# A change to a kernel

A Trainium2 kernel in raw Bass. Each change is traced through the code before it is run; then its result is given, and at the end why.

## The inputs

From the reference program:

~~~python
D_MODEL = 1024
BATCH = 1
SEQ = 256
DEPTH = 2
N_MIXERS = 2
N_HEADS = 16
HEAD_DIM = D_MODEL // N_HEADS
Q_BLOCK = 128
CONV_WIDTH = 3
D_FF = 4 * D_MODEL
PLE_DIM = 256
N_ATTN = (DEPTH + 1) // 2
N_CONV = DEPTH // 2
RMS_EPS = 1e-6
NEG_INF = -1e30
CHUNK = 64
N_A_LAYERS = DEPTH // 2
N_B_LAYERS = DEPTH - N_A_LAYERS
RWKV_HEAD = 64
RWKV_HEADS = D_MODEL // RWKV_HEAD
DECAY_LORA = 64
A_LORA = 64
GATE_LORA = 160
LNX_EPS = 64e-5
DA_HEAD_DIM = 64
DA_HEADS = D_MODEL // (2 * DA_HEAD_DIM)
DA_V_DIM = 2 * DA_HEAD_DIM
ROPE_DIM = DA_HEAD_DIM // 4
ROPE_THETA = 500000.0
SUBLN_EPS = 1e-5
D_FF_2 = ((8 * D_MODEL + 3 * 256 - 1) // (3 * 256)) * 256
NORM_EPS = 1e-6
_drawn_inputs = setup_inputs
def setup_inputs(seed=0):
    out = dict(first_inputs(seed))
    for name, value in second_inputs(seed + 1).items():
        if name != "x":
            out[name + "_2"] = value
    return out
def setup_inputs(seed=0):
    import zlib
    import numpy as np
    out = dict(_drawn_inputs(seed))
    spreads = {}
    factors = {'g_mix_2': 6.025,
     'g_ffn_2': 40.462,
     'rw_w1_2': 24.266,
     'rw_w2_2': 23.449,
     'rw_a0_2': 6.699,
     'rw_k_k_2': 123.078,
     'rw_k_a_2': 4.032,
     'rw_lnx_w_2': 200.0,
     'rw_lnx_b_2': 200.0,
     'kv_g_2': 200.0,
     'k_norm_g_2': 200.0,
     'da_q_norm_g_2': 200.0,
     'da_lam_q1_2': 4.24,
     'da_lam_k1_2': 3.249,
     'da_lam_q2_2': 46.01,
     'da_lam_k2_2': 8.0,
     'da_subln_g_2': 200.0,
     'rw_w0_2': 3.651}
    for name, (base, spread) in spreads.items():
        noise = np.random.default_rng([zlib.crc32(name.encode()), seed]).standard_normal(out[name].shape)
        drawn = base * np.exp(spread * noise) if base else spread * noise
        out[name] = __import__('jax').numpy.asarray(drawn.astype(out[name].dtype))
    for name, factor in factors.items():
        out[name] = (out[name] * factor).astype(out[name].dtype)
    return out
~~~

## The kernel

This version passes the check below. Parts that the changes do not touch are left out, as marked.

~~~python
import concourse.bass as bass
from concourse import mybir
import math
import numpy as np
F32 = mybir.dt.float32
F32R = mybir.dt.float32r
ALU = mybir.AluOpType
ACT = mybir.ActivationFunctionType
AX = mybir.AxisListType
D = 1024
S = 256
NH = 16
NCHUNK_LOG = 5
NEG = -1.0e30
EM05 = 0.6065306597126334
LAM_INIT = 0.8 - 0.6 * math.exp(-0.3)
C_ID = 0
C_M1T = 128
C_LV = 256
C_SUI = 896
C_BD = 1152
C_CM = 1280
C_DM = 1408
C_TRI = 1536
C_ONE = 1664
C_COS = 1792
C_SIN = 1808
C_N = 1824
# ... lines 29 to 51 left out
    def __init__(self, sem):
        self.sem, self.n, self.ops, self.seen = sem, 0, [], {}
    def wait(self, *toks):
        for t in toks:
            if t is None:
                continue
            if isinstance(t, list):
                self.wait(*t)
                continue
            sem, val = t
            if self.seen.get(sem.name, 0) < val:
                self.seen[sem.name] = val
                self.ops.append(lambda e, sem=sem, val=val: e.wait_ge(sem, val))
    def go(self, fn, *toks):
        self.wait(*toks)
        self.ops.append(fn)
    def do(self, fn, *toks):
        self.wait(*toks)
        self.n += 1
        self.ops.append(lambda e: fn(e).then_inc(self.sem, 1))
        return (self.sem, self.n)
    def play(self, e):
        for f in self.ops:
            f(e)
NSPLIT, NSTAGE, NPAR = 5, 5, 3
LOOK = NSPLIT - 1
# ... lines 78 to 85 left out
    pe, ve, ac, po, sp = ctx["engines"]
# ... lines 87 to 89 left out
        def _(e):
            sp.play(e)
        @block.gpsimd
        def _(e):
            po.play(e)
        @block.scalar
        def _(e):
            ac.play(e)
        @block.vector
        def _(e):
            ve.play(e)
        @block.tensor
        def _(e):
            pe.play(e)
def emit(nc, A, out, ctx, stop=None, dbg=None):
# ... lines 105 to 107 left out
    def at(name, where, shape, dt=F32):
        return nc.alloc_sbuf_tensor_at(name, shape, dt, offset=where)
    def place(nbytes):
        o = off[0]
        off[0] += (nbytes + 31) // 32 * 32
        assert off[0] <= end, (off[0], end)
        return o
    def sb(name, shape, dt=F32):
        n = 4
        for x in shape[1:]:
            n *= x
        return at(name, place(n), shape, dt)
    sem_n = [0]
    def sem(name):
        sem_n[0] += 1
        return nc.alloc_semaphore(name)
    PS = nc.alloc_psum_tensor("PS", [128, 4096], F32)
    def bank(b, lo=0, hi=512, p0=0, p1=128):
        return PS[p0:p1, b * 512 + lo:b * 512 + hi]
    pe, ve, ac, po, sp = (Eng(sem(f"s_{x}")) for x in ("pe", "ve", "ac", "po", "sp"))
    ctx["engines"] = (pe, ve, ac, po, sp)
    SH = [sb(f"SH{i}", [128, 1024], F32R) for i in range(NSPLIT)]
    SL = [sb(f"SL{i}", [128, 1024], F32R) for i in range(NSPLIT)]
    ST = [sb(f"ST{i}", [128, 1024]) for i in range(NSTAGE)]
    PR = [sb(f"PR{i}", [128, 1024]) for i in range(NPAR)]
    CC = sb("CC", [128, C_N])
    IDR = sb("IDR", [128, 128], F32R)
    CMR = sb("CMR", [128, 128], F32R)
    DMR = sb("DMR", [128, 128], F32R)
    X = sb("X", [128, 2, D])
    SM = sb("SM", [128, 736])
    SBT = sb("SBT", [128, S])
    DG = sb("DG", [128, 2, 128])
    ASZ = 8256
    arena = place(14 * ASZ)
    def ar(name, slot, shape, dt=F32, extra=0):
        return at(name, arena + slot * ASZ + extra, shape, dt)
    XS = [(ar(f"XH{i}", 2 * i, [128, 8, S], F32R), ar(f"XL{i}", 2 * i + 1, [128, 8, S], F32R)) for i in range(2)]
    ID = CC[:, 0:128]
    def small(lo, n=1):
        return SM[:, lo:lo + n]
# ... lines 149 to 151 left out
    def dma_once(dst, src, *toks, eng=None):
        s_misc[0] += 1
        s = sem(f"s_m{s_misc[0]}")
        (eng or sp).go(lambda e: e.dma_start(dst, src).then_inc(s, 16), *toks)
        return (s, 16)
# ... lines 157 to 159 left out
    def u(src, cols=1024, p0=0, p1=128, gain=None):
        units.append(([(p0, p1, cols, src)], p0, p1, cols))
        gains.append(gain)
    def rows(w, kb, c0, c1):
        return w[kb * 128:(kb + 1) * 128, c0:c1]
# ... lines 165 to 171 left out
    def mlp_units(i):
        def down(g):
            for k in range(8):
                u(rows(A["w_mlp_down"][i], g * 8 + k, 0, 1024))
        for g in range(4):
            for k in range(8):
                u(rows(A["w_mlp_up"][i], k, g * 1024, g * 1024 + 1024), gain=8 + 24 * i + k)
            if g:
                down(g - 1)
        down(3)
    def ple_units(i):
        for k in range(2):
            u(rows(A["w_ple_proj"][i], k, 0, 1024))
        for k in range(8):
            u(rows(A["w_ple_gate"][i], k, 0, 1024), gain=16 + 24 * i + k)
    FG = [512] * 5 + [256]
# ... lines 188 to 199 left out
        for _ in range(FG[-1] // 128):
# ... lines 201 to 240 left out
    def prow(src, n=1024):
        params.append((src, n))
# ... lines 243 to 255 left out
    def par_load():
        i = par_at[0]
        if i >= len(params):
            return
        par_at[0] += 1
        src, n = params[i]
        sp.go(lambda e: e.dma_start(PR[i % NPAR][:, 0:n], src.partition_broadcast(128)).then_inc(s_par[i % NPAR], 16),
              par_free.get(i - NPAR))
    def param():
        i = par_at[1]
        par_at[1] += 1
        assert i < par_at[0]
        return PR[i % NPAR], (s_par[i % NPAR], 16 * (i // NPAR + 1)), i
    def par_done(i, *toks):
        par_free[i] = list(toks)
        if par_at[0] == i + NPAR:
            par_load()
# ... lines 273 to 309 left out
        _, p0, p1, cols = units[i]
# ... lines 311 to 328 left out
    def take_group(n):
        i = n_used[0]
        n_used[0] += n
        while n_split[0] <= min(i + LOOK, len(units) - 1):
            unit_split()
        assert n_split[0] >= i + n
        return [(j, SH[j % NSPLIT], SL[j % NSPLIT]) for j in range(i, i + n)]
    def take():
        r = take_group(1)[0]
        pe.wait(split_tok[r[0]])
        return r
    def mm(o, l, r, start, stop, skip=True):
        pe.go(lambda e: e.matmul(o, l, r, start=start, stop=stop, skip_group_check=skip))
    def mm_t(o, l, r, start, stop, skip=True):
        return pe.do(lambda e: e.matmul(o, l, r, start=start, stop=stop, skip_group_check=skip))
    def mm3(o, l, r, start, stop):
        mm(o, l[0], r[0], start, False)
        mm(o, l[0], r[1], False, False)
        return mm_t(o, l[1], r[0], False, stop)
    def tr(o, i):
        pe.go(lambda e: e.transpose(o, i, ID))
    def tr_t(o, i):
        return pe.do(lambda e: e.transpose(o, i, ID))
    def kind_a(xs, kbs, banks, first=True, last=True, xt=None, end=False):
        tok = [None, None]
        kbs = list(kbs)
        groups = [[k] for k in kbs]
        if xt is not None and len(kbs) >= 3:
            groups = [kbs[0:3]] + [[k] for k in kbs[3:]]
        if end:
            cut = sum(len(g) for g in groups) - 3
            groups = [g for g in groups if g[-1] < kbs[0] + cut] + [kbs[cut:]]
        assert sum(len(g) for g in groups) == len(kbs)
        for g in groups:
            us = take_group(len(g))
            for m in range(2):
                if xt is not None and g is groups[0]:
                    pe.wait(xt[m])
                for k, (i, h, l) in zip(g, us):
                    pe.wait(split_tok[i])
                    for n in range(2):
                        ls = [x[:, k, m * 128:(m + 1) * 128] for x in xs]
                        rs = [x[:, n * 512:(n + 1) * 512] for x in (h, l)]
                        tok[m] = mm3(bank(banks[2 * m + n]), ls, rs, first and k == kbs[0], last and k == kbs[-1])
            for i, _, _ in us:
                pe_done[i] = tok[1]
        return tok
    def kind_b(xs, kbs, banks, nblk=8, first=True, last=True):
        for k in kbs:
            i, h, l = take()
            for f in range(nblk):
                o = bank(banks[f // 2], (f % 2) * 256, (f % 2) * 256 + 256)
                ls = [x[:, f * 128:(f + 1) * 128] for x in (h, l)]
                rs = [x[:, k, :] for x in xs]
                tok = mm3(o, ls, rs, first and k == kbs[0] and f % 2 == 0, last and k == kbs[-1] and f % 2 == 1)
            pe_done[i] = tok
        return tok
    t_x = [dma_once(X[:, m, :], A["x"][0][m * 128:m * 128 + 128, :]) for m in range(2)]
    t_id = dma_once(CC[:, 0:128], A["consts"][:, 0:128])
    GT = small(656, 80)
    t_gt = dma_once(GT, A["gains"])
    for _ in range(NSTAGE):
        unit_load()
    t_cc = dma_once(CC[:, 128:C_N], A["consts"][:, 128:C_N])
    BFO = small(600, 16)
    t_bf = dma_once(BFO, A["b_forget"][0].partition_broadcast(128))
    MH = small(639)
    t_mh = po.do(lambda e: e.memset(MH, -0.5))
    MHW = small(560, 32)
# ... lines 398 to 401 left out
    def rest_of_constants():
        for _ in range(NPAR):
            par_load()
        toks = [ve.do(lambda e, d=d, c=c: e.tensor_copy(d[:, :], CC[:, c:c + 128]), t_cc) for d, c in ((IDR, 0), (CMR, C_CM), (DMR, C_DM))]
        pe.wait(t_cc, toks)
        ve.wait(t_cc)
        po.wait(t_cc)
    bfree = {b: None for b in range(8)}
    xfree = [None, None]
    JK = ar("JK", 4, [128, 2, D])
    jk_free = [None]
    xtok = list(t_x)
    def rstd(dst, src, n, eps, *toks):
        w = dst.shape[-1]
        a = ve.do(lambda e: e.tensor_scalar(dst, src, 1.0 / n, eps, ALU.mult, ALU.add), *toks)
        return po.do(lambda e: e.tensor_tensor(dst, dst, MHW[:, 0:w], ALU.pow), a)
    def squares(src, m, dst, *toks):
        return ac.do(lambda e: e.activation(JK[:, m, :], src, ACT.Square, accum_out=dst), *toks, jk_free[0])
    def transpose_split(src, stok, m, banks, xs, outf=None, *toks):
        st = stok if isinstance(stok, tuple) and isinstance(stok[0], list) else (stok, stok)
        cs = slice(m * 128, m * 128 + 128)
        r = []
        for n in range(2):
            pe.wait(bfree[banks[n]], st[n])
            for b in range(4):
                t = tr_t(bank(banks[n], b * 128, b * 128 + 128), src[:, n * 512 + b * 128:n * 512 + b * 128 + 128])
            if outf is None:
                ps = bank(banks[n]).rearrange("p (b t) -> p b t", b=4)
                bs = slice(4 * n, 4 * n + 4)
                h = ac.do(lambda e, ps=ps, bs=bs: e.activation(xs[0][:, bs, cs], ps, ACT.Copy), t, *toks)
                l = ve.do(lambda e, ps=ps, bs=bs: e.tensor_tensor(xs[1][:, bs, cs], ps, xs[0][:, bs, cs].bitcast(F32), ALU.subtract), h, *toks)
                bfree[banks[n]] = l
                r += [h, l]
        if outf is not None:
            ps = PS[:, banks[0] * 512:banks[0] * 512 + 1024].rearrange("p (b t) -> p b t", b=8)
            assert banks[1] == banks[0] + 1
            r = outf(m, ps, t)
            bfree[banks[0]] = bfree[banks[1]] = r
        return r
    XN = ar("XN", 5, [128, 2, D])
    xn_free = [None, None]
    RT_ = small(500, 2)
# ... lines 444 to 464 left out
    def raw_t(base):
        r = [transpose_split(X[:, m, :], xparts[m], m, (base + 2 * m, base + 2 * m + 1), XS[0], None, xfree[0]) for m in range(2)]
        sq = [squares(X[:, m, :], m, small(500 + m), xtok[m], rt_free[0]) for m in range(2)]
        return r, rstd(RT_, RT_, D, 1e-6, sq)
    rt_free = [None]
    def row_scale(tok, b):
        a = [ve.do(lambda e, m=m: e.tensor_scalar(DG[:, m, :], ID, small(500 + m), None, ALU.mult), tok, sbt_free[0]) for m in range(2)]
        pe.wait(bfree[b], a)
        for m in range(2):
            t = mm_t(bank(b, m * 128, m * 128 + 128), CC[:, C_ONE:C_ONE + 128], DG[:, m, :], True, True)
        r = ve.do(lambda e: e.tensor_copy(SBT[:, :], bank(b, 0, 256)), t, sbt_free[0])
        bfree[b] = r
        return r
    sbt_free = [None]
    SQ = small(506, 4)
    S2, S4, RQ = small(510, 2), small(512, 2), small(514, 2)
    def powers(tok):
        a = ve.do(lambda e: e.tensor_tensor(S2, RT_, RT_, ALU.mult), tok)
        return ve.do(lambda e: e.tensor_tensor(S4, S2, S2, ALU.mult), a)
    def add_norm(p, banks, tok, src=None, pw=None):
        g, gt, gi = p
# ... lines 486 to 522 left out
    def wait_banks(bs):
        pe.wait(*[bfree[b] for b in bs])
    def debug(name, aps, toks):
        for dst, src in aps:
            t = dma_once(dst, src, *toks)
            finals.append(t)
        raise Stop
    finals = []
    ctx["finals"] = finals
    def attention(QT, KT, V, tq, tk, tv, diff, aug, ON, after=None):
        E = [ar(f"E{diff}{i}", 6, [128, 384], F32, 1536 * i) for i in range(4)]
        PT = [ar(f"PT{diff}{i}", 7, [128, 384], F32, 1536 * i) for i in range(3)]
        PC = [ar(f"PC{diff}{i}", *((7, [128, 384], F32, 1536 * (3 + i)) if i < 2 else (6, [128, 384], F32, 6144))) for i in range(3)]
        NM = small(0, 32)
        RS = small(32, 32)
        RI = small(64, 32)
        NL = small(96, 32)
# ... lines 540 to 542 left out
        MR = DMR if diff else CMR
        def scores(h):
# ... lines 545 to 547 left out
            wait_banks([b])
            pe.wait(tq, tk)
            for qb in range(2):
                n = 128 * (qb + 1)
# ... lines 552 to 556 left out
        def softmax(h):
            b = h % 4
            a = ve.do(lambda e: e.tensor_reduce(NM[:, 2 * h:2 * h + 1], bank(b, 0, 128), AX.X, ALU.max, negate=True), st[h])
            a = ve.do(lambda e: e.tensor_reduce(NM[:, 2 * h + 1:2 * h + 2], bank(b, 128, 384), AX.X, ALU.max, negate=True))
            for qb in range(2):
                c0, c1 = 128 * qb, 128 * qb + 128 * (qb + 1)
                x = ac.do(lambda e, c0=c0, c1=c1, qb=qb: e.activation(
                    E[h % 4][:, c0:c1], bank(b, c0, c1), ACT.Exp, bias=NM[:, 2 * h + qb:2 * h + qb + 1],
                    accum_out=RS[:, 2 * h + qb:2 * h + qb + 1]), a, efree.get(h % 4))
            bfree[b] = x
            ex[h] = x
# ... lines 568 to 667 left out
    FL = small(128, 32)
# ... lines 669 to 675 left out
    FE, FN = small(160, 32), small(192, 32)
    for m in range(2):
        a = ve.do(lambda e, m=m: e.tensor_tensor(FL[:, m * 16:m * 16 + 16], bank(m, 0, 16), BFO, ALU.add), t, t_bf)
        bfree[m] = a
# ... lines 680 to 686 left out
    kind_b(XS[0], range(3), (4, 5, 6, 7), last=False)
# ... lines 688 to 691 left out
    CF = ar("CF", 8, [16, 4, S])
    CR = ar("CR", 8, [16, 4, S], F32R, 4096)
    AQ = ar("AQ", 9, [4, 16, S], F32R)
    AK = ar("AK", 11, [4, 16, S], F32R)
    a = ve.do(lambda e: e.tensor_copy(CF[:, 0, :], bank(0, 0, 256, 0, 16)), t)
    bfree[0] = a
# ... lines 698 to 708 left out
    QT, KT = ar("QT0", 4, [128, 8, S]), ar("KT0", 5, [128, 8, S])
    V0 = ar("V0", 13, [128, 2, D])
    def evac_b(dst, banks, tok, scale, *toks):
        a = ac.do(lambda e: e.activation(dst[:, 0:4, :], PS[:, banks[0] * 512:banks[0] * 512 + 1024].rearrange("p (b t) -> p b t", b=4),
                                         ACT.Copy, scale=scale), tok, *toks)
        b = ve.do(lambda e: e.tensor_scalar(dst[:, 4:8, :], PS[:, banks[2] * 512:banks[2] * 512 + 1024].rearrange("p (b t) -> p b t", b=4),
                                            scale, None, ALU.mult), tok, *toks)
        for k in banks[0:2]:
            bfree[k] = a
        for k in banks[2:4]:
            bfree[k] = b
        return [a, b]
    def evac_a(dst, banks, tok, *toks, scaled=False):
        sc = small(500) if scaled else 1.0
        a = ac.do(lambda e: e.activation(dst[:, 0, :], PS[:, banks[0] * 512:banks[0] * 512 + 1024], ACT.Copy, scale=sc), tok[0], *toks)
        if scaled:
            b = ve.do(lambda e: e.tensor_scalar(dst[:, 1, :], PS[:, banks[2] * 512:banks[2] * 512 + 1024], small(501), None, ALU.mult), tok[1], *toks)
        else:
            b = ve.do(lambda e: e.tensor_copy(dst[:, 1, :], PS[:, banks[2] * 512:banks[2] * 512 + 1024]), tok[1], *toks)
        bfree[banks[0]] = bfree[banks[1]] = a
        bfree[banks[2]] = bfree[banks[3]] = b
        return [a, b]
    t = kind_b(XS[0], range(3, 8), (4, 5, 6, 7), first=False)
    tq = evac_b(QT, (4, 5, 6, 7), t, 0.125, xn_free, jk_free[0])
    wait_banks([0, 1, 2, 3])
    t = kind_b(XS[0], range(8), (0, 1, 2, 3))
    tk = evac_b(KT, (0, 1, 2, 3), t, 1.0, xn_free)
# ... lines 736 to 738 left out
    kind_a(XS[0], range(5), (4, 5, 6, 7), last=False)
    pe.wait(taug)
    next(heads)
    kind_a(XS[0], range(5, 6), (4, 5, 6, 7), first=False, last=False)
    next(heads)
    kind_a(XS[0], range(6, 7), (4, 5, 6, 7), first=False, last=False)
# ... lines 745 to 748 left out
    for _ in heads:
# ... lines 750 to 755 left out
    pe.wait([ro[j] for j in range(8)])
    t = kind_a(XS[0], range(8), (4, 5, 6, 7), end=True)
    xfree[0] = t[1]
# ... lines 759 to 761 left out
    HR = [ar(f"HR{i}", 6 + i, [128, 8, S]) for i in range(2)]
    HU = ar("HU", 8, [128, 8, S])
    HX = [(ar(f"HXH{i}", 9 + 2 * i, [128, 8, S], F32R), ar(f"HXL{i}", 10 + 2 * i, [128, 8, S], F32R)) for i in range(2)]
# ... lines 765 to 767 left out
    def mlp(layer, po_):
        xt, rt = raw_t(0)
        pw = powers(rt)
        PTT = ar(f"PTT{layer}", 13, [128, 2, S])
        PH = ar(f"PTH{layer}", 13, [128, 2, S], F32R, 2048)
        PL = ar(f"PTL{layer}", 13, [128, 2, S], F32R, 4096)
# ... lines 774 to 778 left out
        R = HR[0]
# ... lines 780 to 793 left out
        def down(g):
            wait_banks([4, 5, 6, 7] if g == 0 else [])
            pe.wait(hx[g])
            t = kind_a(HX[g % 2], range(8), (4, 5, 6, 7), first=g == 0, last=g == 3, end=g == 3)
            hx_free[g % 2] = t[1]
            return t
# ... lines 800 to 813 left out
    def ple(i, pp):
        SG, EE = ar(f"SG{i}", 6, [128, 2, D]), ar(f"EE{i}", 7, [128, 2, D])
# ... lines 816 to 819 left out
        xfree[0] = tg[1]
# ... lines 821 to 840 left out
    CG = ar("CG", 6, [128, 8, S])
    ZP = ar("ZP", 7, [128, 8, S])
    ZC = ar("ZC", 8, [128, 8, S])
    ZB = ar("ZB", 9, [128, 8, S])
# ... lines 845 to 858 left out
    for _ in range(2):
# ... lines 860 to 870 left out
    xfree[0] = t
# ... lines 872 to 885 left out
    xfree[1] = t[1]
# ... lines 887 to 895 left out
    HT = ar("HT", 6, [128, 8, S + 1])
    HH = ar("HH", 7, [128, 8, S])
    XI = ar("XI", 8, [128, 8, S])
    z0 = ve.do(lambda e: e.memset(HT[:, :, 0:1], 0.0), hr_free[0], xend)
    def to_ht(m, ps, t):
        cs = slice(1 + m * 128, 1 + m * 128 + 128)
        if m == 0:
            return ac.do(lambda e: e.activation(HT[:, :, cs], ps, ACT.Copy), t, hr_free[0], xend)
        return ve.do(lambda e: e.tensor_copy(HT[:, :, cs], ps), t, hr_free[0], xend)
# ... lines 905 to 908 left out
    XM = XS + [(ar("XH2", 9, [128, 8, S], F32R), ar("XL2", 10, [128, 8, S], F32R))]
# ... lines 910 to 923 left out
    SG, AG, GG = ar("SGR", 9, [128, 2, D]), ar("AGR", 10, [128, 2, D]), ar("GGR", 11, [128, 2, D])
    LH = ar("LH", 4, [128, 1, S], F32R)
    LL = ar("LL", 4, [128, 1, S], F32R, 1024)
    LF = ar("LF", 4, [128, 2, S], F32, 2048)
    GH = ar("GH", 4, [128, 1, S], F32R, 4096)
    GL = ar("GL", 4, [128, 1, S], F32R, 5120)
    GH2 = ar("GH2", 4, [128, 1, S], F32R, 6144)
    GL2 = ar("GL2", 4, [128, 1, S], F32R, 7168)
    KN = ar("KN", 12, [128, 2, D])
    KK = ar("KK", 13, [128, 2, D])
# ... lines 934 to 942 left out
    tk = kind_a(XM[0], range(5, 8), (0, 1, 2, 3), first=False)
    xfree[0] = tk[1]
# ... lines 945 to 950 left out
    xfree[1] = t1
    pe.wait(m4)
    for k in range(8):
        t2 = mm3(bank(5, 0, 256), [x[:, k * 128:k * 128 + 128] for x in (h, l)], [x[:, k, :] for x in XM[2]], k == 0, k == 7)
    pe_done[i] = t2
    ek = evac_a(KN, (0, 1, 2, 3), tk, xend)
    a = ac.do(lambda e: e.activation(LF[0:64, 0, :], bank(4, 0, 256, 0, 64), ACT.Tanh), t1, xend, jk_free[0])
    b = ac.do(lambda e: e.activation(LF[64:128, 0, :], bank(5, 0, 256, 64, 128), ACT.Copy), t2, xend)
    bfree[4], bfree[5] = a, b
    c = ac.do(lambda e: e.activation(LH[:, 0, :], LF[:, 0, :], ACT.Copy), a, b)
    dd = ve.do(lambda e: e.tensor_tensor(LL[:, 0, :], LF[:, 0, :], LH[:, 0, :].bitcast(F32), ALU.subtract), c, xend)
    lf_read = [c, dd]
# ... lines 963 to 965 left out
    for kk in range(2):
# ... lines 967 to 972 left out
        pe_done[i] = t
    xfree[0] = t
    m0 = mix(0, 1)
    for o, (hh_, ll_) in enumerate(((GH, GL), (GH2, GL2))):
        a = ac.do(lambda e, o=o: e.activation(LF[:, o, :], bank(6 + o, 0, 256), ACT.Sigmoid), t, lf_read)
        bfree[6 + o] = a
        b = ac.do(lambda e, o=o, hh_=hh_: e.activation(hh_[:, 0, :], LF[:, o, :], ACT.Copy), a, xend)
        c = ve.do(lambda e, o=o, hh_=hh_, ll_=ll_: e.tensor_tensor(ll_[:, 0, :], LF[:, o, :], hh_[:, 0, :].bitcast(F32), ALU.subtract), b, xend)
        gsp = [b, c]
# ... lines 982 to 985 left out
    for which in range(2):
# ... lines 987 to 990 left out
        for m in range(2):
# ... lines 992 to 994 left out
            tt.append(t)
        g, gt, gi = param()
        dst = (SG, AG)[which]
        for m in range(2):
            a = ve.do(lambda e, m=m, g=g, dst=dst, base=base: e.tensor_tensor(dst[:, m, :], PS[:, (base + 2 * m) * 512:(base + 2 * m) * 512 + 1024], g[:, :], ALU.add), tt[m], gt, t2)
            bfree[base + 2 * m] = bfree[base + 2 * m + 1] = a
            b = ac.do(lambda e, m=m, dst=dst: e.activation(dst[:, m, :], dst[:, m, :], ACT.Sigmoid), a)
        par_done(gi, a)
        if which == 0:
            t_sg = b
# ... lines 1005 to 1019 left out
    lora_done = tt[1]
    tgg = evac_a(GG, (0, 1, 2, 3), tt, xend)
    m3 = mix(3, 0)
    def bc32(x):
        return x.unsqueeze(2).to_broadcast([128, 32, 64])
    def hd(x):
        return x[:, :, :].rearrange("p m (h d) -> p (m h) d", d=64)
    kkp, kkt, kki = param()
    kap, kat, kai = param()
    NS = small(320, 32)
    TT = ar("TT", 4, [128, 2, D])
# ... lines 1031 to 1038 left out
    def cumsum(col):
        for b4 in range(4):
            m, n = b4 // 2, b4 % 2
            t = mm_t(bank(b4), CC[:, col:col + 128], SG[:, m, n * 512:n * 512 + 512], True, True)
        return t
    t = cumsum(C_SUI + 128)
    PI = ar("PI", 8, [128, 2, D])
    PP = ar("PP", 7, [128, 2, D])
    PX = ar("PX", 2, [128, 2, D])
    ps2 = PS[:, 0:2048].rearrange("p (m d) -> p m d", m=2)
    c = ve.do(lambda e: e.tensor_reduce(NS, hd(TT), AX.X, ALU.add), b)
    c = ve.do(lambda e: e.tensor_scalar(NS, NS, 1e-24, None, ALU.max), c)
    c = po.do(lambda e: e.tensor_tensor(NS, NS, MHW, ALU.pow), c)
    kind_a(XM[1], range(4, 5), (4, 5, 6, 7), first=False, last=False)
    t_pi = ac.do(lambda e: e.activation(PI[:, :, :], ps2, ACT.Exp, scale=EM05), t, m3)
    kind_a(XM[1], range(5, 6), (4, 5, 6, 7), first=False, last=False)
    t_pp = ac.do(lambda e: e.activation(PP[:, :, :], ps2, ACT.Exp, scale=-EM05), m3)
    for b4 in range(4):
        bfree[b4] = t_pp
    kind_a(XM[1], range(6, 7), (4, 5, 6, 7), first=False, last=False)
    t_kk = ve.do(lambda e: e.tensor_tensor(hd(KK), hd(KK), bc32(NS), ALU.mult), c)
    trr = kind_a(XM[1], range(7, 8), (4, 5, 6, 7), first=False)
    xfree[1] = trr[1]
    RN = ar("RN", 5, [128, 2, D])
    er = evac_a(RN, (4, 5, 6, 7), trr, xn_free)
    wait_banks([4, 5, 6, 7])
    pe.wait(m3)
# ... lines 1066 to 1071 left out
    t = cumsum(C_SUI)
    t_px = ac.do(lambda e: e.activation(PX[:, :, :], ps2, ACT.Exp, scale=-EM05), t, xfree[1])
    for b4 in range(4):
        bfree[b4] = t_px
# ... lines 1076 to 1080 left out
    PE_ = small(384, 32)
    t_pe = ve.do(lambda e: e.tensor_copy(PE_, bank(0, 0, 32)), t)
    bfree[0] = t_pe
    rkp, rkt, rki = param()
    BO = small(352, 32)
# ... lines 1086 to 1097 left out
    tvv = kind_a(XM[0], range(6, 8), (4, 5, 6, 7), first=False)
    xfree[0] = tvv[1]
    t_bo = ve.do(lambda e: e.tensor_reduce(BO, hd(TT), AX.X, ALU.add), a)
    VN = ar("VN", 6, [128, 2, D])
    ev = evac_a(VN, (4, 5, 6, 7), tvv, m3)
    nat_ready = [tb_, tk_, tr_, ta_]
    Ra, Aa, Ba, Ka = RN, KK, AG, KN
    allp = [t for t in (tvv[1], trr[1], t)]
    free_slots = {0: [0, 1, 2, 3], 1: [4, 7, 8, 9]}
    class Set:
        pass
    sets = []
    for s in range(2):
        Z_ = Set()
        Z_.s = s
        sl = free_slots[s]
        def cut(name, j, extra, shape):
            return ar(f"{name}_{s}", sl[j], shape, F32, extra)
# ... lines 1116 to 1133 left out
        sets.append(Z_)
    sui2 = CC[:, C_SUI:C_SUI + 256].unsqueeze(1).to_broadcast([128, 2, 256])
    y_tok = []
    def q4(x):
        return x.rearrange("p (q t) -> p q t", q=4)
    def head(p, z):
        _, b1, b2, _ = z.bk
# ... lines 1141 to 1146 left out
        for m in range(2):
            for x, src in enumerate((Aa, Ra, Ba, Ka)):
                t = tr_t(bank(z.bk[1 + m], x * 128, x * 128 + 128), src[:, m, pc])
            bfree[z.bk[1 + m]] = ac.do(lambda e, m=m: e.activation(flat[:, m, :], bank(z.bk[1 + m]), ACT.Copy), t, fr)
            tt.append(bfree[z.bk[1 + m]])
        bd = CC[:, C_BD:C_BD + 128].rearrange("p (c k) -> p c k", c=2).unsqueeze(1).to_broadcast([128, 2, 2, 64])
        z.bbs = []
        for m in range(2):
            for dst, src in ((z.BB, Ba), (z.KB, Ka)):
                s_ = src[:, m, pc].rearrange("p (h k) -> p h k", h=2).unsqueeze(2).to_broadcast([128, 2, 2, 64])
                o_ = dst[:, m, :, :].rearrange("p h (c k) -> p h c k", c=2)
                z.bbs.append(po.do(lambda e, s_=s_, o_=o_: e.tensor_tensor(o_, s_, bd, ALU.mult), nat_ready, fr))
        z.am = po.do(lambda e: e.tensor_copy(z.AM[:, :, 0:64].rearrange("p (m h) k -> p m h k", m=2),
                                             Aa[:, :, pc].rearrange("p m (h k) -> p m h k", h=2)), nat_ready, fr)
        yield
        pe.wait(tt)
        T4 = z.T4
        for x, dst in ((2, z.LG), (3, z.MG)):
# ... lines 1165 to 1172 left out
            if x == 2:
                z.lg = c
                def bc(col):
                    return CC[:, col:col + 128].unsqueeze(1).to_broadcast([128, 4, 128])
                c = ve.do(lambda e: e.tensor_tensor(z.XT[:, :, :], z.LG[:, :, 0:128], bc(C_M1T), ALU.mult), c, fr)
                z.xt = ve.do(lambda e: e.tensor_tensor(z.XT[:, :, :], z.XT[:, :, :], bc(C_ID), ALU.add), c)
            else:
                z.mg = c
            yield
        wait_banks([b1])
        pe.wait(z.xt)
        for q in range(4):
            t = tr_t(bank(b1, q * 128, q * 128 + 128), z.XT[:, q, :])
        z.xx = ac.do(lambda e: e.activation(z.XX[:, :, :], q4(bank(b1)), ACT.Copy), t, fr)
        bfree[b1] = z.xx
        wait_banks([b2])
        pe.wait(z.mg, ev)
        for m in range(2):
            for hl in range(2):
                q = 2 * m + hl
                h = 2 * p + hl
                t = mm_t(bank(b2, q * 64, q * 64 + 64), z.MG[:, q, 0:128], VN[:, m, h * 64:h * 64 + 64], True, True)
        z.mv = ac.do(lambda e: e.activation(z.AM[:, :, 64:128], q4(bank(b2, 0, 256)), ACT.Copy), t, fr)
        bfree[b2] = z.mv
        yield
    def solve(p, z):
        b0, b1, b2, b3 = z.bk
        xx, xt = z.xx, z.xt
        for n in range(5):
            wait_banks([b0])
            pe.wait(xx, z.lg)
            for q in range(4):
                t = mm_t(bank(b0, q * 128, q * 128 + 128), z.LG[:, q, 0:128], z.XX[:, q, :], True, True)
            lv = CC[:, C_LV + 128 * n:C_LV + 128 * n + 128].unsqueeze(1).to_broadcast([128, 4, 128])
            zt = ve.do(lambda e, lv=lv: e.tensor_tensor(z.Z[:, :, :], q4(bank(b0)), lv, ALU.mult), t, z.head_free)
            bfree[b0] = zt
            yield
            wait_banks([b2])
            pe.wait(zt, xt)
            if n < 4:
# ... lines 1213 to 1215 left out
                bfree[b2] = xx
                yield
                wait_banks([b1])
                pe.wait(xx)
                for q in range(4):
                    t = tr_t(bank(b1, q * 128, q * 128 + 128), z.XX[:, q, :])
                xt = ac.do(lambda e: e.activation(z.XT[:, :, :], q4(bank(b1)), ACT.Copy), t)
                bfree[b1] = xt
            else:
# ... lines 1225 to 1227 left out
                bfree[b2] = xt
                yield
        wait_banks([b0])
        pe.wait(xt, z.mv, z.am)
        for q in range(4):
            t = mm_t(bank(b0, q * 128, q * 128 + 128), z.XT[:, q, :], z.AM[:, q, :], True, True)
        wz = ac.do(lambda e: e.activation(z.WZ[:, :, :], q4(bank(b0)), ACT.Copy), t, z.head_free)
        bfree[b0] = wz
        yield
        wait_banks([b1, b2])
        pe.wait(wz, z.bbs)
# ... lines 1239 to 1245 left out
        bfree[b1] = qt
        ets = []
        for hl in range(2):
            r0 = 64 * hl
            idh = CC[r0:r0 + 64, r0:r0 + 64].unsqueeze(1).to_broadcast([64, 4, 64])
            ets.append(ve.do(lambda e, r0=r0, idh=idh: e.tensor_tensor(
                z.ET[r0:r0 + 64, :, r0:r0 + 64], bank(b2, 0, 256, r0, r0 + 64).rearrange("p (c k) -> p c k", c=4), idh, ALU.add),
                t2_, z.zero, z.tail_free))
        bfree[b2] = ets
# ... lines 1255 to 1273 left out
        z.head_free = [t, qt, ets]
        yield
    def tail(p, z):
        b0, _, _, b3 = z.bk
        pc = slice(p * 128, p * 128 + 128)
        tf, fr = z.tf, z.tail_free
        for c in range(3):
# ... lines 1281 to 1285 left out
            tb2 = ve.do(lambda e, c=c: e.tensor_tensor(z.TB[:, c, :].rearrange("p (h v) -> p h v", h=2),
                                                       z.TC[:, c, :].unsqueeze(1).to_broadcast([128, 2, 64]), bd2, ALU.mult), tc_, fr)
            yield
            pe.wait(tb2, z.qt)
            c1 = c + 1
# ... lines 1291 to 1293 left out
        bfree[b0] = tc_
        y = ac.do(lambda e: e.activation(Ra[:, :, pc], bank(b3, 0, 256).rearrange("p (m t) -> p m t", m=2), ACT.Copy), t)
        bfree[b3] = y
        z.tail_free = t
        y_tok.append(y)
    def run(gens):
        gens = list(gens)
        while gens:
            for g in list(gens):
                try:
                    next(g)
                except StopIteration:
                    gens.remove(g)
# ... lines 1307 to 1309 left out
    def finish(d, toks):
        def cols(x):
            return x[:, :, 256 * d:256 * d + 256].rearrange("p m (h v) -> p m h v", v=64)
        def row(x):
            return x[:, 256 * d:256 * d + 256].unsqueeze(1).to_broadcast([128, 2, 256])
        def st(base):
            return small(base, 32).rearrange("p (m h) -> p m h", m=2)[:, :, 4 * d:4 * d + 4]
        def b64(x):
            return x.unsqueeze(3).to_broadcast([128, 2, 4, 64])
        y, y2 = cols(Ra), Ra[:, :, 256 * d:256 * d + 256]
        yq = KK[:, :, 256 * d:256 * d + 256]
        mu, vr, bo = st(416), st(448), st(352)
        bv = po.do(lambda e: e.tensor_tensor(cols(VN), cols(VN), b64(bo), ALU.mult), toks, t_bo)
        a = ve.do(lambda e: e.tensor_reduce(mu, y, AX.X, ALU.add), toks)
        yield
        a = ve.do(lambda e: e.tensor_scalar(mu, mu, 1.0 / 64, None, ALU.mult), a)
        yield
        a = ve.do(lambda e: e.tensor_tensor(y, y, b64(mu), ALU.subtract), a)
        yield
        b = ac.do(lambda e: e.activation(yq, y2, ACT.Square), a)
        c = ve.do(lambda e: e.tensor_reduce(vr, cols(KK), AX.X, ALU.add), b)
        yield
        c = ve.do(lambda e: e.tensor_scalar(vr, vr, 1.0 / 64, 64e-5, ALU.mult, ALU.add), c)
        mh = MHW[:, 0:8].rearrange("p (m h) -> p m h", m=2)
        c = po.do(lambda e: e.tensor_tensor(vr, vr, mh, ALU.pow), c)
        yield
        c = ve.do(lambda e: e.tensor_tensor(y, y, b64(vr), ALU.mult), c)
        yield
        c = ve.do(lambda e: e.tensor_tensor(y2, y2, row(lw), ALU.mult), c, lwt)
        yield
        c = ve.do(lambda e: e.tensor_tensor(y2, y2, row(lb), ALU.add), c, lbt)
        yield
        c = ve.do(lambda e: e.tensor_tensor(y2, y2, VN[:, :, 256 * d:256 * d + 256], ALU.add), c, bv)
        yield
        y_res[d // 2].append(ve.do(lambda e: e.tensor_tensor(y2, y2, GG[:, :, 256 * d:256 * d + 256], ALU.mult), c, tgg))
    run([head(0, sets[0]), head(1, sets[1])])
# ... lines 1346 to 1353 left out
    if stop == "scan":
        debug("x", [(dbg, Ra[:, :, :])], y_tok)
    res = [transpose_split(Ra[:, m, :], ([y_res[0]], [y_res[1]]), m, (2 * m, 2 * m + 1), XS[0], None, scan_done) for m in range(2)]
    q = res[1]
    xn_free[0] = xn_free[1] = q
    jk_free[0] = scan_done
    wait_banks([4, 5, 6, 7])
    t = kind_a(XS[0], range(8), (4, 5, 6, 7), xt=res, end=True)
    xfree[0] = xfree[1] = t[1]
    def add_plain(banks, tok, scaled=False):
        for m in range(2):
            d_ = []
            for n in range(2):
                x_, o_ = X[:, m, n * 512:n * 512 + 512], bank(banks[2 * m + n])
                if scaled:
                    d_.append(ve.do(lambda e, x_=x_, o_=o_, m=m: e.scalar_tensor_tensor(x_, o_, small(500 + m), x_, ALU.mult, ALU.add), tok[m]))
                else:
                    d_.append(ve.do(lambda e, x_=x_, o_=o_: e.tensor_tensor(x_, x_, o_, ALU.add), tok[m]))
                bfree[banks[2 * m + n]] = d_[n]
            xparts[m] = ([d_[0]], [d_[1]])
            xtok[m] = d_[1]
    add_plain((4, 5, 6, 7), t)
    if stop == "rwkv":
# ... lines 1377 to 1379 left out
    def ffn():
# ... lines 1381 to 1384 left out
        R = HR[0]
        def act(g, tok):
            nb = FG[g] // 128
            xh, xl = HX[g % 2]
            gp = PS[:, 0:nb * 256].rearrange("p (b t) -> p b t", b=nb)
            up = PS[:, nb * 256:2 * nb * 256].rearrange("p (b t) -> p b t", b=nb)
            sb = SBT[:, :].unsqueeze(1).to_broadcast([128, nb, S])
            a = ve.do(lambda e: e.tensor_tensor(R[:, 0:nb, :], gp, sb, ALU.mult), tok, tsb, hr_free[0])
            sbt_free[0] = a
            a = ac.do(lambda e: e.activation(R[:, 0:nb, :], R[:, 0:nb, :], ACT.Silu), a)
            b = ve.do(lambda e: e.tensor_tensor(HU[:, 0:nb, :], up, R[:, 0:nb, :], ALU.mult), a, tok, hr_free[0])
            for k in range(4):
                bfree[k] = [a, b]
            c = ac.do(lambda e: e.activation(xh[:, 0:nb, :], HU[:, 0:nb, :], ACT.Copy), b, hx_free[g % 2])
            d_ = ve.do(lambda e: e.tensor_tensor(xl[:, 0:nb, :], HU[:, 0:nb, :], xh[:, 0:nb, :].bitcast(F32), ALU.subtract), b, c, hx_free[g % 2])
            hr_free[0] = d_
            hx[g] = [c, d_]
        def down(g):
            if g == 0:
                wait_banks([4, 5, 6, 7])
            pe.wait(hx[g])
            t = kind_a(HX[g % 2], range(FG[g] // 128), (4, 5, 6, 7), first=g == 0, last=g == len(FG) - 1)
            hx_free[g % 2] = t[1]
            return t
        for g, n in enumerate(FG):
            wait_banks([0, 1, 2, 3])
            t = kind_b(XS[0], range(8), (0, 1, 2, 3), nblk=2 * n // 128)
            if g == len(FG) - 1:
                xfree[0] = t
            act(g, t)
            if g:
                down(g - 1)
        t = down(len(FG) - 1)
        add_plain((4, 5, 6, 7), t, scaled=True)
        rt_free[0] = xtok[1]
    ffn()
    if stop == "ffn":
        debug("x", [(dbg, X[:, :, :])], xtok)
    fdone = [hx_free, hr_free[0]]
    LQ = ar("LQ", 8, [128, 4, 64])
    LM = small(232, 8)
    tl = []
    for n, nm in enumerate(("da_lam_q1_2", "da_lam_k1_2", "da_lam_q2_2", "da_lam_k2_2")):
        tl.append(dma_once(LQ[:, n, :], A[nm][0].partition_broadcast(128), fdone))
    QG = ar("QG", 8, [128, 3, 128], F32, 1024)
    tl.append(dma_once(QG[:, 0, 0:64], A["k_norm_g_2"].partition_broadcast(128), fdone))
    tl.append(dma_once(QG[:, 1, 0:64], A["da_q_norm_g_2"][0].partition_broadcast(128), fdone))
    tl.append(dma_once(QG[:, 2, :], A["da_subln_g_2"][0].partition_broadcast(128), fdone))
    NLAM = LM[:, 4:5]
    ve.wait(tl)
    for j in range(2):
        a = ve.do(lambda e, j=j: e.tensor_tensor(LQ[:, 2 * j, :], LQ[:, 2 * j, :], LQ[:, 2 * j + 1, :], ALU.mult), t_cw)
        a = ve.do(lambda e, j=j: e.tensor_reduce(LM[:, j:j + 1], LQ[:, 2 * j, :], AX.X, ALU.add), a)
    a = ac.do(lambda e: e.activation(LM[:, 2:4], LM[:, 0:2], ACT.Exp), a)
    a = ve.do(lambda e: e.tensor_tensor(LM[:, 5:6], LM[:, 3:4], LM[:, 2:3], ALU.subtract), a)
    a = ve.do(lambda e: e.tensor_scalar(NLAM, LM[:, 5:6], LAM_INIT, None, ALU.subtract), a)
    a = ve.do(lambda e: e.tensor_scalar(QG[:, 2, :], QG[:, 2, :], 1.0 - LAM_INIT, None, ALU.mult), tl)
    xt, rt = raw_t(0)
    QK = ar("QK", 6, [128, 2, D])
    QS = ar("QS", 7, [128, 2, D])
    RT = ar("RT", 8, [128, 5, 2 * 16 * 8], F32, 3072)
    KT2, QT2 = ar("KT2", 9, [128, 8, S]), ar("QT2", 10, [128, 8, S])
    V2 = ar("V2", 11, [128, 2, D])
    qk_free = [fdone]
    out_toks = []
    def qk_rope(tok, banks, gi, scale, DT):
        e1 = evac_a(QK, banks, tok, qk_free[0], scaled=True)
        NQ = small(464 - 208, 32)
        b = [ac.do(lambda e, m=m: e.activation(QS[:, m, :], QK[:, m, :], ACT.Square), e1, qk_free[0]) for m in range(2)]
        yield
        c = ve.do(lambda e: e.tensor_reduce(NQ, hd(QS), AX.X, ALU.add), b)
        c = rstd(NQ, NQ, 64, 1e-6, c)
        yield
        yield
        yield
        d_ = ve.do(lambda e: e.tensor_tensor(hd(QK), hd(QK), bc32(NQ), ALU.mult), c)
        g = QG[:, gi, 0:64].unsqueeze(1).to_broadcast([128, 32, 64])
        d_ = ve.do(lambda e: e.tensor_tensor(hd(QK), hd(QK), g, ALU.mult), d_)
        yield
        r4 = RT[:, :, :].rearrange("p x (m h j) -> p x m h j", m=2, h=16)
        v = QK[:, :, :].rearrange("p m (h d) -> p m h d", d=64)
        cos = CC[:, C_COS:C_COS + 16].rearrange("p (m j) -> p m j", m=2).unsqueeze(2).to_broadcast([128, 2, 16, 8])
        sin = CC[:, C_SIN:C_SIN + 16].rearrange("p (m j) -> p m j", m=2).unsqueeze(2).to_broadcast([128, 2, 16, 8])
        x1, x2 = v[:, :, :, 0:8], v[:, :, :, 8:16]
        t0 = ve.do(lambda e: e.tensor_tensor(r4[:, 0], x1, cos, ALU.mult), d_)
        t0 = ve.do(lambda e: e.tensor_tensor(r4[:, 1], x2, sin, ALU.mult))
        t0 = ve.do(lambda e: e.tensor_tensor(r4[:, 2], x2, cos, ALU.mult))
        t0 = ve.do(lambda e: e.tensor_tensor(r4[:, 3], x1, sin, ALU.mult))
        t0 = ve.do(lambda e: e.tensor_tensor(x1, r4[:, 0], r4[:, 1], ALU.subtract), t0)
        t0 = ve.do(lambda e: e.tensor_tensor(x2, r4[:, 2], r4[:, 3], ALU.add))
        yield
        rr = []
        for m in range(2):
            def to(m, ps, t):
                cs = slice(m * 128, m * 128 + 128)
                return ac.do(lambda e: e.activation(DT[:, :, cs], ps, ACT.Copy, scale=scale), t, fdone)
            rr.append(transpose_split(QK[:, m, :], t0, m, (banks[2 * m], banks[2 * m] + 1), None, to))
        qk_free[0] = rr
        out_toks.append(rr)
    def weave(xs, banks, gen, steps=8):
        for k in range(8):
            t = kind_a(xs, range(k, k + 1), banks, first=k == 0, last=k == 7)
            if k < steps:
                next(gen, None)
        return t
    ve.wait(rt)
    ac.wait(rt)
    wait_banks([4, 5, 6, 7])
    t = kind_a(XS[0], range(8), (4, 5, 6, 7), xt=xt)
    wait_banks([0, 1, 2, 3])
    rope = qk_rope(t, (4, 5, 6, 7), 0, 1.0, KT2)
    t2 = weave(XS[0], (0, 1, 2, 3), rope)
    for _ in rope:
        pass
    wait_banks([4, 5, 6, 7])
    rope = qk_rope(t2, (0, 1, 2, 3), 1, 0.125, QT2)
    t3 = weave(XS[0], (4, 5, 6, 7), rope)
    xfree[0] = t3[1]
    for _ in rope:
        pass
    tk, tq = out_toks
    tv = evac_a(V2, (4, 5, 6, 7), t3, fdone, scaled=True)
    rt_free[0] = tv
    ON2 = ar("ON2", 12, [128, 2, D])
    ve.wait(qk_free[0])
    ac.wait(qk_free[0])
    QS2 = ar("QS2", 4, [128, 2, D])
    NO = small(144, 16).rearrange("p (h m v) -> p h m v", h=2, m=2)
    on_done = [None, None]
    def sub_norm(hf, toks):
        cs = slice(512 * hf, 512 * hf + 512)
        no = NO[:, hf]
        hv = lambda x: x[:, :, cs].rearrange("p m (h d) -> p m h d", d=128)
        b = [ac.do(lambda e, m=m: e.activation(QS2[:, m, cs], ON2[:, m, cs], ACT.Square), toks[m], xn_free, jk_free[0]) for m in range(2)]
        yield
        c = ve.do(lambda e: e.tensor_reduce(no, hv(QS2), AX.X, ALU.add), b)
        c = ve.do(lambda e: e.tensor_scalar(no, no, 1.0 / 128, 1e-5, ALU.mult, ALU.add), c)
        c = po.do(lambda e: e.tensor_tensor(no, no, MHW[:, 0:8].rearrange("p (m h) -> p m h", m=2), ALU.pow), c)
        yield
        c = ve.do(lambda e: e.tensor_tensor(hv(ON2), hv(ON2), no.unsqueeze(3).to_broadcast([128, 2, 4, 128]), ALU.mult), c)
        on_done[hf] = ve.do(lambda e: e.tensor_tensor(hv(ON2), hv(ON2), QG[:, 2, :].unsqueeze(1).unsqueeze(1).to_broadcast([128, 2, 4, 128]), ALU.mult), c)
    for _ in attention(QT2, KT2, V2, tq, tk, [tv], 1, None, ON2, sub_norm):
        pass
    c = on_done[1]
    xt = [transpose_split(ON2[:, m, :], ([on_done[0]], [on_done[1]]), m, (2 * m, 2 * m + 1), XS[0], None, xfree[0]) for m in range(2)]
    q = xt[1]
    jk_free[0] = c
    wait_banks([4, 5, 6, 7])
    t = kind_a(XS[0], range(8), (4, 5, 6, 7), xt=xt, end=True)
    xfree[0] = t[1]
    add_plain((4, 5, 6, 7), t)
    hr_free[0] = hx_free[0] = hx_free[1] = [t[1], q]
    if stop == "da":
        debug("x", [(dbg, X[:, :, :])], xtok)
    ffn()
    for m in range(2):
        finals.append(dma_once(out[0, m * 128:(m + 1) * 128, :], X[:, m, :], xtok[m]))
    assert n_used[0] == len(units), (n_used, len(units))
def host_arrays(inputs):
    arrays = {}
    for name, v in inputs.items():
        if name == "p":
            arrays["pT"] = np.ascontiguousarray(np.asarray(v)[:, 0].transpose(0, 2, 1))
        elif name == "conv_w":
            arrays["conv_wT"] = np.ascontiguousarray(np.asarray(v)[0].reshape(24, 128).T)
        elif name == "rw_mu_2":
            arrays["rw_muT"] = np.ascontiguousarray(np.asarray(v)[0].reshape(48, 128).T)
        else:
            arrays[name] = np.ascontiguousarray(v)
    arrays["consts"] = constant_array()
    ng = np.asarray(inputs["norm_g"])
# ... lines 1556 to 1559 left out
def kernel(**inputs):
    import concourse.bacc as bacc
    from concourse.bass_utils import run_bass_kernel_spmd
    nc = bacc.Bacc("TRN2", target_bir_lowering=False, num_devices=1)
    arrays = host_arrays(inputs)
    A = {n: nc.dram_tensor("in_" + n, a.shape, mybir.dt.from_np(a.dtype), kind="ExternalInput").ap() for n, a in arrays.items()}
    out = nc.dram_tensor("out_x", (1, S, D), F32, kind="ExternalOutput").ap()
    program(nc, A, out)
    r = run_bass_kernel_spmd(nc, [{"in_" + n: a for n, a in arrays.items()}], core_ids=[0])
    return r.results[0]["out_x"]
~~~

## The check

Each version is built for the chip and then run in the instruction-level simulator with its race detector on. The run must end, and the outputs must be finite and agree with the reference within bounds. A version can fail by a data race, a semaphore race, a deadlock, NaN or inf, wrong values, a read of memory that it has not written, or a refusal by the build. The simulator fills memory that was never written with NaN and refuses most reads of bytes that still belong to an earlier tile.

## Change 1, to the kernel above

~~~diff
--- before.py
+++ after.py
@@ -1445,22 +1445,29 @@
     RT = ar("RT", 8, [128, 5, 2 * 16 * 8], F32, 3072)
     KT2, QT2 = ar("KT2", 9, [128, 8, S]), ar("QT2", 10, [128, 8, S])
     V2 = ar("V2", 11, [128, 2, D])
+    QK2 = ar("QK2", 12, [128, 2, D])
     qk_free = [fdone]
-    out_toks = []
-    def qk_rope(tok, banks, gi, scale, DT):
-        e1 = evac_a(QK, banks, tok, qk_free[0], scaled=True)
+    def qk_rope(tok, banks, gi, scale, DT, tbanks, out_toks, QK, QS, qk_free):
+        e1 = [ac.do(lambda e, m=m: e.activation(QK[:, m, :], PS[:, banks[2 * m] * 512:banks[2 * m] * 512 + 1024], ACT.Copy, scale=small(500 + m)), tok[m], qk_free[0])
+              for m in range(2)]
+        for m in range(4):
+            bfree[banks[m]] = e1[m // 2]
         NQ = small(464 - 208, 32)
         b = [ac.do(lambda e, m=m: e.activation(QS[:, m, :], QK[:, m, :], ACT.Square), e1, qk_free[0]) for m in range(2)]
         yield
         c = ve.do(lambda e: e.tensor_reduce(NQ, hd(QS), AX.X, ALU.add), b)
         c = rstd(NQ, NQ, 64, 1e-6, c)
-        yield
-        yield
-        yield
-        d_ = ve.do(lambda e: e.tensor_tensor(hd(QK), hd(QK), bc32(NQ), ALU.mult), c)
-        g = QG[:, gi, 0:64].unsqueeze(1).to_broadcast([128, 32, 64])
-        d_ = ve.do(lambda e: e.tensor_tensor(hd(QK), hd(QK), g, ALU.mult), d_)
-        yield
+        g = QG[:, gi, 0:64].unsqueeze(1).to_broadcast([128, 16, 64])
+        def hm(m):
+            return QK[:, m, :].rearrange("p (h d) -> p h d", d=64)
+        gd = []
+        for m in range(2):
+            d_ = (ve, ve)[m].do(lambda e, m=m: e.tensor_tensor(hm(m), hm(m), g, ALU.mult), b)
+            gd.append(d_)
+            yield
+        for m in range(2):
+            d_ = ve.do(lambda e, m=m: e.tensor_tensor(hm(m), hm(m), NQ[:, 16 * m:16 * m + 16].unsqueeze(2).to_broadcast([128, 16, 64]), ALU.mult), c, gd)
+            yield
         r4 = RT[:, :, :].rearrange("p x (m h j) -> p x m h j", m=2, h=16)
         v = QK[:, :, :].rearrange("p m (h d) -> p m h d", d=64)
         cos = CC[:, C_COS:C_COS + 16].rearrange("p (m j) -> p m j", m=2).unsqueeze(2).to_broadcast([128, 2, 16, 8])
@@ -1468,6 +1475,7 @@
         x1, x2 = v[:, :, :, 0:8], v[:, :, :, 8:16]
         t0 = ve.do(lambda e: e.tensor_tensor(r4[:, 0], x1, cos, ALU.mult), d_)
         t0 = ve.do(lambda e: e.tensor_tensor(r4[:, 1], x2, sin, ALU.mult))
+        yield
         t0 = ve.do(lambda e: e.tensor_tensor(r4[:, 2], x2, cos, ALU.mult))
         t0 = ve.do(lambda e: e.tensor_tensor(r4[:, 3], x1, sin, ALU.mult))
         t0 = ve.do(lambda e: e.tensor_tensor(x1, r4[:, 0], r4[:, 1], ALU.subtract), t0)
@@ -1478,36 +1486,34 @@
             def to(m, ps, t):
                 cs = slice(m * 128, m * 128 + 128)
                 return ac.do(lambda e: e.activation(DT[:, :, cs], ps, ACT.Copy, scale=scale), t, fdone)
-            rr.append(transpose_split(QK[:, m, :], t0, m, (banks[2 * m], banks[2 * m] + 1), None, to))
+            rr.append(transpose_split(QK[:, m, :], t0, m, (tbanks[2 * m], tbanks[2 * m] + 1), None, to))
         qk_free[0] = rr
         out_toks.append(rr)
-    def weave(xs, banks, gen, steps=8):
+    def weave(xs, banks, steps):
         for k in range(8):
             t = kind_a(xs, range(k, k + 1), banks, first=k == 0, last=k == 7)
-            if k < steps:
-                next(gen, None)
+            for g in steps[k]:
+                next(g, None)
         return t
     ve.wait(rt)
     ac.wait(rt)
     wait_banks([4, 5, 6, 7])
     t = kind_a(XS[0], range(8), (4, 5, 6, 7), xt=xt)
     wait_banks([0, 1, 2, 3])
-    rope = qk_rope(t, (4, 5, 6, 7), 0, 1.0, KT2)
-    t2 = weave(XS[0], (0, 1, 2, 3), rope)
-    for _ in rope:
+    tk, tq = [], []
+    rk = qk_rope(t, (4, 5, 6, 7), 0, 1.0, KT2, (0, 1, 2, 3), tk, QK, QS, qk_free)
+    t2 = weave(XS[0], (0, 1, 2, 3), [[rk], [rk], [rk], [], [rk], [rk], [rk], [rk]])
+    wait_banks([4, 5, 6, 7])
+    rq = qk_rope(t2, (0, 1, 2, 3), 1, 0.125, QT2, (0, 1, 2, 3), tq, QK2, QK, [fdone])
+    t3 = weave(XS[0], (4, 5, 6, 7), [[rq], [rq], [rk], [rq], [rq], [rq], [rq], [rq]])
+    xfree[0] = t3[1]
+    for _ in rq:
         pass
-    wait_banks([4, 5, 6, 7])
-    rope = qk_rope(t2, (0, 1, 2, 3), 1, 0.125, QT2)
-    t3 = weave(XS[0], (4, 5, 6, 7), rope)
-    xfree[0] = t3[1]
-    for _ in rope:
-        pass
-    tk, tq = out_toks
     tv = evac_a(V2, (4, 5, 6, 7), t3, fdone, scaled=True)
     rt_free[0] = tv
     ON2 = ar("ON2", 12, [128, 2, D])
-    ve.wait(qk_free[0])
-    ac.wait(qk_free[0])
+    ve.wait(tk, tq)
+    ac.wait(tk, tq)
     QS2 = ar("QS2", 4, [128, 2, D])
     NO = small(144, 16).rearrange("p (h m v) -> p h m v", h=2, m=2)
     on_done = [None, None]
~~~

### Trace

1. Hunks in order.
   - Hunk 1a: adds `QK2` in arena slot 12, [128, 2, 1024] F32, 8192 of 8256 bytes.
   - Hunk 1b: `qk_rope` gains `tbanks, out_toks, QK, QS, qk_free`. Both halves of the evacuation move to ScalarE, with `scale=small(500 + m)`, and `bfree` is set per pair of banks.
   - Hunk 1c: the gain multiply comes first, split by m, waiting on `b`. The `NQ` multiply follows, split by m. Yields move.
   - Hunk 2: one more yield between the RT products.
   - Hunk 3: transposes use `tbanks`. `weave` takes lists of generators. `rk` runs over both weaves, and `rq` gets `QK2` as QK, `QK` as QS and `[fdone]`. Both transpose groups use banks 0 to 3.
   - Hunk 3, near its end: `ve.wait(tk, tq)` and `ac.wait(tk, tq)` replace the waits on `qk_free[0]`.

2. Slot 12 before `QK2`. Its last holders are `KN`, used in the scan, and `HXL1` (i=1 gives slots 11 and 12), used in `ffn()`. The first write to `QK2` is the evacuation, which waits on `qk_free[0]`, here `fdone = [hx_free, hr_free[0]]`. `hx_free[1]` is the PE token of the last matmul that read `HX[1]`, and that matmul follows the writes of its operands through `pe.wait(hx[g])`. The slot is free. `QK2` fits the slot, so no space grows.

3. Operands of the new evacuation. ScalarE reads two PSUM banks of F32 and writes SBUF with a [128, 1] scale. `RT_` is small(500, 2), and `ac.wait(rt)` stands before it. `bfree[banks[m]] = e1[m // 2]` gives banks[0], banks[1] the token e1[0] and banks[2], banks[3] the token e1[1], matching what each activation reads.

4. The generator's segments, counted by yields:
   - call 1: e1, squares `b`
   - call 2: reduce to NQ, `rstd`, gain for m=0
   - call 3: gain for m=1
   - call 4: NQ multiply, m=0
   - call 5: NQ multiply, m=1
   - call 6: `r4[:, 0]`, `r4[:, 1]`
   - call 7: `r4[:, 2]`, `r4[:, 3]`, then `x1`, `x2` written back
   - call 8: transposes and `out_toks.append(rr)`

5. First weave (t2, banks 0 to 3), steps `[[rk], [rk], [rk], [], [rk], [rk], [rk], [rk]]`. k=0,1,2 run rk calls 1,2,3. k=3 runs none. k=4 to 7 run rk calls 4 to 7. Call 7 is emitted after the matmuls of k=7, so token `t2` cannot depend on it. After this weave rk's call 8, the only PE read of its rotated K, is still outstanding.

6. Second weave (t3, banks 4 to 7), steps `[[rq], [rq], [rk], [rq], ...]`. k=0: rq call 1. k=1: rq call 2. k=2: rk call 8. k=3 to 7: rq calls 3 to 7. `for _ in rq` runs call 8. Every segment of both generators is emitted, and both token lists are filled before `tv`.

7. Do PSUM banks collide between rk's transposes and rq's evacuation? rk call 8 uses `tbanks` (0, 1, 2, 3). `pe.wait(bfree[banks[n]], st[n])` sees e1[0] of rq for banks 0, 1 and e1[1] for banks 2, 3. Those copies finish before the transposes write. rq's own call 8 then waits for the `to` copies of rk. Banks 4 to 7 stay with the open accumulation, begun after `wait_banks([4, 5, 6, 7])` on rk's e1. The banks are sound.

8. Shared small buffers. `NQ` is small(256, 32) in both generators. rk reads it in calls 4 and 5 on VectorE, VectorE waits for the second of these reads (`d_`) before `r4[:, 0]` in rk's call 6, and rq rewrites it in its call 2 by a VectorE reduce after that wait. The GpSimd `pow` of rq waits on rq's own VectorE tensor_scalar, whose count is above the rk readers'. `RT` is touched only by VectorE: rk's last read is in call 7, rq's first write in its call 6, with semaphore waits such as rq's `b`, `c` and `d_` chain between. In each generator the gain-first order gives the same product, since `NQ` is computed from the squares `b` made before the gain.

9. The scratch for rq. With the signature `(..., out_toks, QK, QS, qk_free)` and the call `(..., tq, QK2, QK, [fdone])`, the inner name `QS` is the outer `QK` in slot 6. rq call 1 therefore emits on ScalarE `activation(QS[:, m, :], QK[:, m, :], ACT.Square)`, writing slot 6 over all 1024 columns for m=0 and m=1. Is slot 6 dead by then? By step 6 this write is emitted at k=0 of t3, while rk's call 8, `transpose_split(QK[:, m, :], t0, ...)`, is emitted at k=2. Slot 6 still holds the finished K, so it is live.

10. What orders that ScalarE write? Its waits are `e1` and `qk_free[0]` = `fdone`. e1 waits on `t2[m]` and `fdone`. None names rk's `t0` or rk's transposes. rk's transposes wait on `bfree` (rq's e1 tokens) and on `t0`, and neither covers rq's squares, which follow e1 on ScalarE. So the PE reads of slot 6 and the ScalarE squares into slot 6 have no wait between them.

11. Could the weight splits supply an order? `unit_split` is partly left out. At t3 k=0, `take_group(1)` emits splits up to i + 4 before rq call 1. The PE waits before rk's call 8 are `split_tok` of the units at k=0, 1, 2, all emitted before the squares. Tokens emitted earlier cannot include a later ScalarE instruction, so no split orders the squares before the transposes. In the other direction, the squares cannot wait on transposes that are emitted afterwards, since `Eng.do` hands out a token only at emission.

12. Is VectorE involved too? rk call 7 writes `x1` and `x2` inside slot 6. `t2` predates call 7 in emission and cannot prove it done; whether an unseen split makes ScalarE wait for VectorE is not printed. That second overlap is probable; the one in step 11 needs no unseen line. Whatever the timing, the squares also destroy K if they land first.

13. Slot 12 afterwards. `ON2` shares it with `QK2`. rq's transposes read `QK2`, and `tq` holds the ScalarE copies that follow them; `ve.wait(tk, tq)` and `ac.wait(tk, tq)` precede attention. That reuse is ordered.

14. Queue cycle check. PE at k=2 of t3 waits for rq's e1, which needs only `t2` and old tokens, and for rk's `t0`, which needs VectorE work emitted earlier. The visible waits all point backwards in emission, so no cycle appears.

15. Weighing. The banks, NQ, RT and slot 12 hold. The fault is rq's square scratch, laid over slot 6 while rk's rotated K still awaits its PE transposes. The unordered ScalarE write against PE reads exists on every schedule, and a race detector should meet it before outputs are compared. Wrong K values are the secondary result. The forecast is a data race in SBUF.

Verdict before the run: it fails with a data race (chance of passing: 3 in 100).

### Result

The version failed with a data race.

~~~text
RaceCondition: Single-core race (core 0)
WRITE(QK_172) without proper synchronization with prior op WRITE(QK_172) which is DVE instruction #1009, but this WRITE is only synchronized with DVE instructions through #1007.
Prior Instruction I-6266 : DVE TensorTensor wait:S[s_ve]>=1006 out=[dt.float32@QK_172_set:[[2048, 128], [1, 1024]]] in=[dt.float32@QK_172_set:[[2048, 128], [1, 1024]], dt.float32@SM_72_set+256:[[736, 128], [1, 16], [0, 64]]] op=AluOpType.mult  update:S[s_ve]++1
Current Instruction I-3330 : ACT Activation wait:S[s_ac]>=656 out=[dt.float32@QK_172_set:[[2048, 128], [1, 1024]]] in=[dt.float32@QK2_178_set:[[2048, 128], [1, 1024]], 0, 1, 0] func=ActivationFunctionType.Square  update:S[s_ac]++1
~~~

## Trying a fix

Step 9 found this overlap. The current write is `rq`'s m=0 `Square` into QK_172; the prior write, DVE #1009, is `rk`'s m=0 `NQ` multiply, but ScalarE is synchronized only through #1007. `rq` needs a separate square scratch; `JK` in slot 4 is idle.

~~~diff
--- before.py
+++ after.py
@@ -1505,5 +1505,5 @@
     t2 = weave(XS[0], (0, 1, 2, 3), [[rk], [rk], [rk], [], [rk], [rk], [rk], [rk]])
     wait_banks([4, 5, 6, 7])
-    rq = qk_rope(t2, (0, 1, 2, 3), 1, 0.125, QT2, (0, 1, 2, 3), tq, QK2, QK, [fdone])
+    rq = qk_rope(t2, (0, 1, 2, 3), 1, 0.125, QT2, (0, 1, 2, 3), tq, QK2, JK, [fdone])
     t3 = weave(XS[0], (4, 5, 6, 7), [[rq], [rq], [rk], [rq], [rq], [rq], [rq], [rq]])
     xfree[0] = t3[1]
~~~

`rq` no longer touches slot 6. The last writers of `JK`, the squares of `raw_t`, feed `rt`, and `ac.wait(rt)` covers them. The reduce that reads `JK` precedes the tokens in `tq`, on which ScalarE waits before `QS2` reuses slot 4. No space is added. What remains is a second fault between the interleaved generators, in `NQ` or `RT` on VectorE, or in left-out attention lines; the printed order makes either unlikely. Chance of passing: 88 in 100.

The patched version passed the check.

The run confirms the one-argument patch on this check; the patched version was not run on a chip. It cures the fault: `rq`'s squares go to `JK`, so nothing of `rq` writes slot 6 and `rk`'s K survives to its transposes. No wait is added, and the interleaving, the gain-first order and `QK2` all stay. Only the reuse of `QK` as scratch is given up. The other hunks passed together and are not proven singly.

## Why change 1 failed

The deciding rule is the check's, and the Trainium skill's architecture page agrees: engines run independently, and unsynchronized access by two of them to the same memory is a hazard. Before the change, `for _ in rope: pass` finished the first generator before the second began, and the second waited on `qk_free[0]`, then the tokens of the copies behind the K transposes. A chip would be harmed, since the squares can replace K before its transposes. Not run.

The trace in hindsight. The forecast was right. Step 9 decided it: "the inner name `QS` is the outer `QK` in slot 6", with `rk` unfinished. Steps 10 and 11 rest the race on the PE transposes. The reported pair is instead VectorE's m=0 `NQ` multiply against the Square. Step 12 came near but named only call 7, leaving out call 4. The result settles its doubt: splits did not order ScalarE behind that multiply, nor then behind the later call 7.

Step 1 is false in "Both halves of the evacuation move to ScalarE": `evac_a` already put m=0 there, so only m=1 moves. Step 11 reasons about the partly left-out `unit_split`, but its emission-order argument stands on the printed `take_group`.

To carry over. When interleaved generators take their buffers as arguments, map each inner name to its outer buffer, then check that the second generator's first write is ordered, directly or through other waits, after the first's writes of that buffer and its reads of what the buffer holds. Where tokens are handed out only at emission, as by `Eng.do` here, a read that the first has still to emit cannot be waited on, so the overwriting write must be emitted after it or go to another buffer.
